# A change to a kernel

A Trainium2 kernel in raw Bass for eight cores. Each change is traced through the code before it is run; then its result is given, and at the end why.

## The inputs

From the reference program:

~~~python
D_MODEL = 1024
BATCH = 4
SEQ = 4096
DEPTH = 1
MIX_WIDTH = D_MODEL
CONV_WIDTH = MIX_WIDTH // 2
CONV_KERNEL = 31
GM_WIDTH = MIX_WIDTH - CONV_WIDTH
GM_HEADS = 8
GM_HEAD_DIM = GM_WIDTH // GM_HEADS
CHUNK = 128
IN_COLS = 2 * CONV_WIDTH + 2 * GM_WIDTH
MEM_LEN = 256
XA_HEADS = 4
XA_HEAD_DIM = D_MODEL // XA_HEADS
FFN_HIDDEN = ((8 * D_MODEL // 3 + 255) // 256) * 256
RMS_EPS = 1e-6
LN_EPS = 1e-5
def setup_inputs(seed: int = 0) -> dict:
    key = jax.random.key(seed)
    ks = jax.random.split(key, 24)
    f32 = jnp.float32
    def nrm(k, shape, scale):
        return jax.random.normal(k, shape, f32) * scale
    def gain(k, n):
        return jnp.ones((n,), f32) + 0.05 * jax.random.normal(k, (n,), f32)
    return {
        "x": nrm(ks[0], (BATCH, SEQ, D_MODEL), 1.0),
        "mem": nrm(ks[1], (BATCH, MEM_LEN, D_MODEL), 1.0),
        "norm_mix_g": gain(ks[2], D_MODEL),
        "w_in": nrm(ks[3], (D_MODEL, IN_COLS), D_MODEL ** -0.5),
        "b_in": nrm(ks[4], (IN_COLS,), 0.02),
        "conv_w": nrm(ks[5], (CONV_KERNEL, CONV_WIDTH), CONV_KERNEL ** -0.5),
        "conv_b": nrm(ks[6], (CONV_WIDTH,), 0.02),
        "conv_ln_g": gain(ks[7], CONV_WIDTH),
        "conv_ln_b": nrm(ks[8], (CONV_WIDTH,), 0.02),
        "gm_ln_g": gain(ks[9], GM_WIDTH),
        "gm_ln_b": nrm(ks[10], (GM_WIDTH,), 0.02),
        "gm_w_s": nrm(ks[11], (GM_HEADS, CHUNK, CHUNK), CHUNK ** -0.5),
        "gm_b_s": jnp.ones((GM_HEADS, CHUNK), f32) + 0.1 * jax.random.normal(ks[12], (GM_HEADS, CHUNK), f32),
        "w_out": nrm(ks[13], (MIX_WIDTH, D_MODEL), MIX_WIDTH ** -0.5),
        "norm_xa_g": gain(ks[14], D_MODEL),
        "mem_norm_g": gain(ks[15], D_MODEL),
        "xa_wq": nrm(ks[16], (D_MODEL, D_MODEL), D_MODEL ** -0.5),
        "xa_wkv": nrm(ks[17], (D_MODEL, 2 * D_MODEL), D_MODEL ** -0.5),
        "xa_wo": nrm(ks[18], (D_MODEL, D_MODEL), D_MODEL ** -0.5),
        "norm_ffn_g": gain(ks[19], D_MODEL),
        "ffn_w_gate_up": nrm(ks[20], (D_MODEL, 2 * FFN_HIDDEN), D_MODEL ** -0.5),
        "ffn_w_down": nrm(ks[21], (FFN_HIDDEN, D_MODEL), FFN_HIDDEN ** -0.5),
        "final_norm_g": gain(ks[22], D_MODEL),
    }
~~~

## The kernel

This version passes the check below. Parts that the changes do not touch are left out, as marked.

~~~python
import numpy as np
import concourse.bass as bass
import concourse.mybir as mybir
from concourse.bass_utils import run_bass_kernel_spmd
F32 = mybir.dt.float32
BF16 = mybir.dt.bfloat16
AF = mybir.ActivationFunctionType
ALU = mybir.AluOpType
NCORES = 8
D = 1024
TOK = 2048
NSUB = TOK // 128
# ... lines 13 to 30 left out
class Flag:
    def __init__(self, nc, name, tables):
        self.sem = nc.alloc_semaphore(name)
# ... lines 34 to 37 left out
    def hit(self, *key):
        self.n += 1
        self.at[key] = self.n
        return 1
    def count(self, *key):
        return self.known.get(key, 1)
class Bank:
    def __init__(self, nc, i, half):
        self.half = half
        self.t = half[:, (i % 4) * 512:(i % 4 + 1) * 512]
        self.full = nc.alloc_semaphore("bank%d_full" % i)
        self.out = nc.alloc_semaphore("bank%d_out" % i)
        self.n = 0
    def f32(self, n=512):
        return self.t[:, 0:n]
    def b16(self):
        return self.t.bitcast(BF16)
class Ring:
# ... lines 56 to 59 left out
    def take(self, *key):
        b = self.banks[self.i % len(self.banks)]
        self.i += 1
        self.where[key] = (b, b.n)
        b.n += 1
        return self.where[key]
    def take4(self, *key):
        self.i = (self.i + 3) // 4 * 4
        return [self.take(*key, j) for j in range(4)]
    def find(self, *key):
        return self.where[key]
class Ctx:
    pass
def rows1(k, g):
    return k.hs1[g % 2] if g < 4 else k.hs1w[(g - 4) % 8]
def rows_landed(eng, k, n):
    eng.wait_ge(k.tr_hs[n % 4], 16 * (n // 4 + 1))
def early3(g):
    return (g + 6 - NSUB,) if NSUB - 6 <= g < NSUB - 2 else ()
def weights_landed(eng, k, g):
    eng.wait_ge(k.tr_P[g % 2], 16 * (g // 2 + 1))
KB = 1024
def declare(nc, tables):
    k = Ctx()
    def din(name, shape):
        return nc.dram_tensor(name, list(shape), F32, kind="ExternalInput").ap()
    k.x_d = din("x", [TOK, D])
    k.xh_d = din("xh", [32, D])
    k.mem_d = din("mem", [MEM, D])
    k.w_in_d = din("w_in", [D, 2048])
    k.w_out_d = din("w_out", [D, D])
    k.wqT_d = din("wqT", [D, D])
    k.wkv_d = din("xa_wkv", [D, 2 * D])
    k.wo_d = din("xa_wo", [D, D])
    k.wgu_d = din("ffn_w_gate_up", [D, 2 * HID])
    k.wd_d = din("ffn_w_down", [HID, D])
    k.g_mix_d = din("norm_mix_g", [D])
    k.g_xa_d = din("norm_xa_g", [D])
    k.g_ffn_d = din("norm_ffn_g", [D])
    k.g_fin_d = din("final_norm_g", [D])
    k.g_mem_d = din("mem_norm_g", [D])
    k.bv_d = din("bv", [512])
# ... lines 102 to 114 stand in the diff
    k.ld_tz = [load("tz%d" % i) for i in range(3)]
    k.ld_win01 = [load("windows_of_three_tiles_%d" % g) for g in range(2)]
    k.ld_win2 = [[load("windows%d_%d" % (i, g)) for g in range(2)] for i in range(4)]
    k.ld_wout = load("wout")
    k.ld_wk, k.ld_wv, k.ld_wq, k.ld_wo = load("wk"), load("wv"), load("wq"), load("wo")
    k.ld_msb, k.ld_gbm, k.ld_gb2, k.ld_gb3, k.ld_gbf = (load(n) for n in ("msb", "gbm", "gb2", "gb3", "gbf"))
    k.ld_wg = [load("wg%d" % i) for i in range(4)]
    k.ld_wu = [load("wu%d" % i) for i in range(4)]
    k.ld_wd = [load("wd%d" % i) for i in range(4)]
    k.st_out = [nc.alloc_semaphore("st_out%d" % i) for i in range(4)]
# ... lines 125 to 135 stand in the diff
    k.aT = flag("glu_transposed")
    k.y, k.ysq = flag("conv_plus_bias"), flag("conv_squared")
    k.gv, k.bn, k.mv = flag("gelu_v"), flag("v_partial_moments"), flag("v_moments")
    k.lnv, k.rsv, k.vh = flag("v_log_variance"), flag("v_rstd"), flag("v_normal")
    k.lmean, k.lln, k.lrstd = flag("ln_mean"), flag("ln_log_variance"), flag("ln_rstd")
    k.sub, k.tt, k.app = flag("ln_centred"), flag("ln_scaled"), flag("ln_applied")
    k.subp = flag("ln_centred_by_pool")
    k.mixg = flag("mix_gm")
    k.mx, k.ex, k.rc, k.pn = flag("row_maximum"), flag("exponentials"), flag("one_over_sum"), flag("attention_rows")
    k.yo = flag("output_rows")
    k.half = flag("half_mean_square")
    halves = [nc.alloc_psum_tensor("ps%s" % n, [128, 2048], F32) for n in "AB"]
    k.banks = [Bank(nc, i, halves[i // 4]) for i in range(8)]
    k.r1 = Ring(k.banks)
    k.r2 = Ring(k.banks)
    k.rs, k.ro, k.rb = Ring(k.banks[0:4]), Ring(k.banks[4:8]), Ring(k.banks[4:8])
    def tile(name, at, shape, dt):
        size = int(np.prod(shape[1:])) * (4 if dt == F32 else 2)
        assert at + size <= 229368 and at % 32 == 0, (name, at)
        return nc.alloc_sbuf_tensor_at("sb_" + name, list(shape), dt, offset=at)
    k.h = tile("h", 16512, [128, NSUB, D], F32)
    p = 16512 + 64 * KB
    k.identb = tile("identb", p, [128, 128], BF16)
    k.ones_b = tile("ones_b", p + 256, [128, 128], BF16)
    k.vec = tile("vec", p + 512, [128, 40], F32)
    k.stat_t = tile("stat", p + 672, [128, 4, NSUB], F32)
    k.lnr_t = tile("lnr", p + 928, [128, 4, NSUB], F32)
    k.rstd_t = tile("rstd", p + 1184, [128, 4, NSUB], F32)
# ... lines 164 to 166 left out
    k.lnv_t = [tile("lnv%d" % i, p + 1760 + 32 * i, [128, 4], F32) for i in range(2)]
    k.rsv_t = [tile("rsv%d" % i, p + 1824 + 32 * i, [128, 4], F32) for i in range(2)]
    SM = p + 1888
    R0 = SM + 192
    R1, R2, R3, R4, R5 = R0 + 32 * KB, R0 + 48 * KB, R0 + 64 * KB, R0 + 72 * KB, R0 + 104 * KB
    R6 = R5 + 16 * KB + 256
    k.hnT1 = tile("hnT1", R0, [128, 8, TOK], BF16)
    k.w_uv = tile("w_uv", R1, [128, 8, D], BF16)
    k.w_glu = tile("w_glu", R2, [128, 8, D], BF16)
    k.tc = tile("tc", R3, [128, 2, 32, 2, 32], BF16)
    k.tbd_t = [tile("tbd%d" % i, at, [128, 32, 2, 64], BF16) for i, at in enumerate((R4, R4 + 8 * KB, R6))]
    k.tbd_t.append(k.tbd_t[0])
# ... lines 179 to 185 stand in the diff
    k.junk1 = tile("junk1", R6, [128, D], BF16)
    k.hs1 = [tile("hs1_%d" % i, R6 + 2 * KB + 2 * KB * i, [128, D], BF16) for i in range(2)]
    k.hs1w = [tile("hs1w%d" % i, R1 + 2 * KB * i, [128, D], BF16) for i in range(8)]
# ... lines 189 to 194 stand in the diff
    k.bv = tile("bv", R6 + 18 * KB + 512, [128, 512], F32)
    k.sigh_t = tile("sigh", R6 + 20 * KB + 512, [128, 4, 32], BF16)
    k.ah_t = tile("ah", R6 + 20 * KB + 768, [128, 4, 32], BF16)
    k.ytmp = [tile("ytmp%d" % i, R6 + 10 * KB + 2 * KB * i, [128, 512], F32) for i in range(2)]
    k.gz = [tile("gz%d" % i, R6 + 6 * KB + 2 * KB * i, [128, 512], F32) for i in range(2)]
    k.gv_t = tile("gv", R3, [128, 8, 512], BF16)
    k.u_t = tile("u", R6 + 10 * KB, [128, 4, 512], BF16)
    k.tgm = [tile("tgm%d" % i, R6 + 2 * KB + 2 * KB * i, [128, 512], F32) for i in range(2)]
    k.w_out = tile("w_out", R4, [128, 8, D], BF16)
    k.gm_t = tile("gm", R4 + 16 * KB, [128, 4, TOK], BF16)
    k.ysq_t = [tile("ysq%d" % i, R2 + 4 * KB * i, [128, 4, 512], BF16) for i in range(2)]
    k.lnm = [tile("ln_mean%d" % i, R2 + 8 * KB + 2 * KB * i, [128, 512], F32) for i in range(2)]
# ... lines 207 to 213 left out
    k.KT = tile("KT", R4 + 44 * KB, [128, 8, MEM], BF16)
# ... lines 215 to 217 left out
    k.gbm = tile("gbm", R6 + 10 * KB, [128, D], F32)
    k.mnT = tile("mnT", R6 + 10 * KB, [128, 8, MEM], BF16)
    k.hs2 = [tile("hs2_%d" % i, R6 + 10 * KB + 2 * KB * i, [128, D], BF16) for i in range(4)]
    k.junk2 = tile("junk2", R6, [128, D], BF16)
    k.gb2 = tile("gb2", R6 + 2 * KB, [128, D], F32)
    k.hnT2 = [tile("hnT2_%d" % i, R4 + 36 * KB + 2 * KB * i, [128, 8, 128], BF16) for i in range(4)]
    k.PT = [tile("PT%d" % i, R4 + 44 * KB + 2 * KB * i, [128, 8, 128], BF16) for i in range(2)]
    k.P = [tile("P%d" % i, R6 + 6 * KB + 2 * KB * i, [128, HEADS, MEM], BF16) for i in range(2)]
# ... lines 226 to 228 left out
    k.wg = [tile("wg0", R4, [128, 8, GMAX * 128], BF16), None]
    k.wu = [tile("wu0", R4 + 12 * KB, [128, 8, GMAX * 128], BF16), None]
    k.wd = [tile("wd0", R4 + 24 * KB, [128, GMAX, D], BF16), None]
# ... lines 232 to 236 left out
    k.gbf = tile("gbf", R6 + 2 * KB, [128, D], F32)
    k.junk3 = k.junk2
    k.hs3 = k.hs2
    k.yb = [tile("yb%d" % j, R4 + 4 * KB * j, [128, D], F32) for j in range(4)]
    k.sgb = [tile("sg%d" % i, R6 + 6 * KB + 2 * KB * i, [128, 512], F32) for i in range(2)]
    k.hmid = [tile("hmid%d" % i, R4 + 36 * KB + 6 * KB * i, [128, GMAX, 512], BF16) for i in range(2)]
    return k
def windows(eng, k, g):
# ... lines 245 to 250 left out
    b, n = k.r1.find("halo")
# ... lines 252 to 256 left out
    eng.wait_ge(k.aT.sem, k.aT.count("halo"))
    block_before(0, 2, 0, last + 1, k.ld_win01[g])
    for c in range(2):
        eng.wait_ge(k.aT.sem, k.aT.count(NT1 - 1, c))
        block_before(c, 1, last + 1, 64, k.ld_win2[c][g])
        own_block(c, 1, last, 64, k.ld_win2[c][g])
    b, n = k.r1.find("glu", NT1 - 1, "a", 3)
    eng.wait_ge(b.full, n + 1)
    for c in range(2, 4):
        eng.wait_ge(k.aT.sem, k.aT.count(NT1 - 1, c))
        block_before(c, 1, 0, 64, k.ld_win2[c][g])
        own_block(c, 1, 0, 64, k.ld_win2[c][g])
# ... lines 269 to 277 stand in the diff
    rows(4)
    rows(5)
# ... lines 280 to 288 stand in the diff
        sp.wait_ge(b.full, n + 1)
    sp.dma_start(out=k.msb[:], in_=k.mem_d.rearrange("(c p) n -> p c n", p=128)).then_inc(k.ld_msb, 16)
    sp.wait_ge(k.mixg.sem, k.mixg.count(NT1 - 1, 3))
    sp.dma_start(out=k.gbm[:], in_=k.g_mem_d.partition_broadcast(128)).then_inc(k.ld_gbm, 16)
    sp.dma_start(out=k.gb2[:], in_=k.g_xa_d.partition_broadcast(128)).then_inc(k.ld_gb2, 16)
    def rows_transposed2(g):
        sp.wait_ge(k.hs.sem, k.hs.count(1, g))
        if g >= 4:
            for hf in range(2):
                b, n = k.rs.find("S", g - 4, hf)
                sp.wait_ge(b.full, n + 1)
        sp.dma_start_transpose(out=k.hnT2[g % 4][:], in_=k.hs2[(g + 2) % 4][:]).then_inc(k.tr_hs[g % 4], 16)
    def rows_transposed3(g):
        sp.wait_ge(k.hs.sem, k.hs.count(2, g))
        sp.dma_start_transpose(out=k.hnT3[:, :, g * 128:(g + 1) * 128],
                               in_=k.hs3[(g + 2) % 4][:]).then_inc(k.tr_hs[g % 4], 16)
    def weights_transposed(g):
        sp.wait_ge(k.pn.sem, k.pn.count(g))
        if g >= 2:
            for hf in range(2):
                b, n = k.ro.find("O", g - 2, hf)
                sp.wait_ge(b.full, n + 1)
        sp.dma_start_transpose(out=k.PT[g % 2][:],
# ... lines 312 to 315 left out
    for g in range(NSUB):
        if g + 1 < NSUB:
            weights_transposed(g + 1)
        if g == 0:
            for hf in range(2):
                b, n = k.rb.find("B", 7, hf)
                sp.wait_ge(b.full, n + 1)
            sp.dma_start(out=k.gb3[:], in_=k.g_ffn_d.partition_broadcast(128)).then_inc(k.ld_gb3, 16)
        if g + 4 < NSUB:
# ... lines 325 to 327 left out
        if g + 5 == NSUB:
            sp.dma_start(out=k.gbf[:], in_=k.g_fin_d.partition_broadcast(128)).then_inc(k.ld_gbf, 16)
    for g in range(4, NSUB):
        rows_transposed3(g)
    for g in range(NSUB - 1):
        sp.wait_ge(k.yo.sem, k.yo.count(g))
        sp.dma_start(out=k.out_d[g * 128:(g + 1) * 128, :], in_=k.yb[g % 4][:]).then_inc(k.st_out[g % 4], 16)
    g = NSUB - 1
    for hf in range(2):
        sp.wait_ge(k.yo.sem, k.yo.count(g, hf))
        sp.dma_start(out=k.out_d[g * 128:(g + 1) * 128, hf * 512:(hf + 1) * 512],
                     in_=k.yb[g % 4][:, hf * 512:(hf + 1) * 512]).then_inc(k.st_last, 16)
    for j in range(4):
        sp.wait_ge(k.st_out[j], 16 * (NSUB // 4 - (j == 3)))
    sp.wait_ge(k.st_last, 32)
# ... lines 343 to 364 left out
def pool_program(pool, k):
    w_in_v = k.w_in_d.rearrange("(k p) n -> p k n", p=128)
    pool.dma_start(out=k.identb[:], in_=k.ident_d).then_inc(k.ld_ident, 16)
    def rows(g):
        pool.dma_start(out=k.h[:, g, :], in_=k.x_d[g * 128:(g + 1) * 128, :]).then_inc(k.ld_x[g], 16)
    for i in range(4):
        pool.dma_start(out=k.w_glu[:, 2 * i:2 * i + 2, :], in_=w_in_v[:, 2 * i:2 * i + 2, 0:D]).then_inc(k.ld_win["q%d" % i], 16)
    for g in range(8, 12):
        rows(g)
    pool.dma_start(out=k.xhalo[0:32, :], in_=k.xh_d).then_inc(k.ld_xh, 16)
    for g in range(12, NSUB):
        rows(g)
    pool.dma_start(out=k.tc[:], in_=k.tz_d[:, 0:2]).then_inc(k.ld_tz[0], 16)
    pool.dma_start(out=k.wst_f[:], in_=k.wst_d).then_inc(k.ld_wst, 16)
    pool.dma_start(out=k.mask_f[:], in_=k.mask_d).then_inc(k.ld_mask, 16)
    pool.dma_start(out=k.kc_t[:], in_=k.bs_d).then_inc(k.ld_bs, 16)
    pool.dma_start(out=k.bv[:], in_=k.bv_d.partition_broadcast(128)).then_inc(k.ld_bv, 16)
# ... lines 382 to 400 stand in the diff
    pool.wait_ge(k.hsx.sem, k.hsx.count("gained"))
    pool.memset(k.tbd_t[2][:].rearrange("p r c t -> p (r c t)").bitcast(F32), 0.0).then_inc(k.zero.sem, k.zero.hit(2))
    pool.wait_ge(k.tbd.sem, k.tbd.count(1, 3))
    pool.dma_start(out=k.tc[:, 1], in_=k.tz_d[:, 3]).then_inc(k.ld_tz[2], 16)
    windows(pool, k, 1)
    for j in range(4):
        b, n = k.r1.find("C", 3, j)
        pool.wait_ge(b.full, n + 1)
    pool.dma_start(out=k.w_out[:], in_=k.w_out_d.rearrange("(k p) n -> p k n", p=128)).then_inc(k.ld_wout, 16)
    def conv_squares(t):
        pool.wait_ge(k.y.sem, k.y.count(3, t))
        if t >= 2:
            b, n = k.r1.find("Eq", t - 2)
            pool.wait_ge(b.full, n + 1)
        for c in range(4):
            src = k.yT[:, c, 32 + 512 * t:32 + 512 * (t + 1)]
            i = pool.tensor_tensor(out=k.ysq_t[t % 2][:, c, :], in0=src, in1=src, op=ALU.mult)
            i.then_inc(k.ysq.sem, k.ysq.hit(t, c))
    def mixed(t):
        for c in range(4):
            b, n = k.r1.find("mix", t, c)
            pool.wait_ge(b.out, n + 1)
            b, n = k.r1.find("u", t, c)
            pool.wait_ge(b.out, n + 1)
            i = pool.tensor_tensor(out=k.gm_t[:, c, 512 * t:512 * (t + 1)], in0=k.tgm[c % 2][:], in1=k.u_t[:, c, :],
                                   op=ALU.mult)
# ... lines 427 to 432 left out
    b, n = k.r1.find("u", 1, 3)
    pool.wait_ge(b.full, n + 1)
    for c in range(4):
        i = pool.tensor_tensor(out=k.t1[c][:], in0=k.yT[:, c, 32:32 + 512], in1=k.lnm[0][:], op=ALU.subtract)
# ... lines 437 to 440 left out
    b, n = k.r1.find("u", NT1 - 1, 3)
# ... lines 442 to 450 left out
    for hf in range(2):
        b, n = k.r1.find("W", NT1 - 1, 3, hf)
        pool.wait_ge(b.full, n + 1)
    load_first_group(pool, k)
    for hf in range(2):
        b, n = k.ro.find("O", NSUB - 1, hf)
        pool.wait_ge(b.full, n + 1)
    rows_landed(pool, k, 16 + NSUB - 1)
    load_group(pool, k, 1)
    for gi in (2, 3):
        b, n = k.r2.find("DN", (gi - 2) * NT2 + NT2 - 1, 3, 1)
        pool.wait_ge(b.full, n + 1)
        load_group(pool, k, gi)
def pe_program(pe, k):
# ... lines 465 to 471 left out
    def transposes(ring, key, src):
        transposes_in(ring.take(*key), src)
    def transposes_in(taken, src):
# ... lines 475 to 478 left out
        for c in range(len(src)):
            i = pe.transpose(out=pv[:, c * 128:(c + 1) * 128], in_=src[c], identity=k.identb[:])
        i.then_inc(b.full, 1)
    def made(ring, *key):
        b, n = ring.find(*key)
        pe.wait_ge(b.out, n + 1)
    def rows(hs):
        return [hs[:, c * 128:(c + 1) * 128] for c in range(8)]
    def A1(t, s):
        g = 4 * t + s
        pe.wait_ge(k.hs.sem, k.hs.count(0, g))
        transposes(k.r1, ("A1", g), rows(rows1(k, g)))
    def hn1(q, t):
        return k.hnT1[:, q, 512 * t:512 * (t + 1)]
    def glu_first():
        early = [k.r1.take("A1", 4 + s) for s in range(2)]
        six = []
        for c in range(3):
            for nm, c0 in (("g", 512), ("a", 0)):
                b, n = k.r1.take("glu", 0, nm, c)
                if n:
                    pe.wait_ge(b.out, n)
                six.append((b, c0 + c * 128))
        for q in range(8):
            if q == 6:
                for s in range(2):
                    pe.wait_ge(k.hs.sem, k.hs.count(0, 4 + s))
                    transposes_in(early[s], rows(rows1(k, 4 + s)))
            if q % 2 == 0:
                pe.wait_ge(k.ld_win["q%d" % (q // 2)], 16)
# ... lines 509 to 515 left out
    def glu_gate(t, c):
        b, n = k.r1.take("glu", t, "g", c)
        group(b, n, b.f32(), [(k.w_glu[:, q, 512 + c * 128:512 + (c + 1) * 128], hn1(q, t)) for q in range(8)])
    def glu_value(t, c):
        b, n = k.r1.take("glu", t, "a", c)
        group(b, n, b.f32(), [(k.w_glu[:, q, c * 128:(c + 1) * 128], hn1(q, t)) for q in range(8)])
    def halo():
        made(k.r1, "halo")
        for nm, c0 in (("g", 512), ("a", 0)):
            b, n = k.r1.take("haloglu", nm)
            if n:
                pe.wait_ge(b.out, n)
            for c in range(4):
                for q in range(8):
                    i = pe.matmul(b.t[:, c * 32:(c + 1) * 32], lhsT=k.w_glu[:, q, c0 + c * 128:c0 + (c + 1) * 128],
# ... lines 531 to 544 stand in the diff
            glu_gate(t, c)
            if t == 0:
                A1(1, 2)
# ... lines 548 to 553 stand in the diff
                if n:
                    pe.wait_ge(b.out, n)
                pv = b.b16()
                for q in range(8):
                    i = pe.transpose(out=pv[:, q * 32:(q + 1) * 32], in_=k.hsh[0:32, q * 128:(q + 1) * 128],
                                     identity=k.identb[0:32, 0:32])
                i.then_inc(b.full, 1)
            if t == 2 and c == 2:
                halo()
            if t == 3 and c == 0:
                pe.wait_ge(k.ones.sem, 1)
                pe.wait_ge(k.wsT.sem, k.wsT.count())
                b, n = k.r1.take("rowsum")
                if n:
                    pe.wait_ge(b.out, n)
                for hd in range(8):
                    i = pe.matmul(b.t[(hd % 2) * 64:(hd % 2 + 1) * 64, (hd // 2) * 128:(hd // 2 + 1) * 128],
                                  lhsT=k.ones_b[:, 0:64], rhs=k.wsT_t[:, hd, :], start=True, stop=True)
                i.then_inc(b.full, 1)
    for ch in range(4):
        four = k.r1.take4("C", ch)
# ... lines 575 to 581 stand in the diff
        for r in range(32):
            b, n = four[r // 8]
            for g in range(2):
                i = pe.matmul(b.half[64 * g:64 * g + 64, r * 64:(r + 1) * 64], lhsT=k.tbd_t[ch][:, r, g, :],
                              rhs=k.win[ch // 2][:, ch % 2, g, :, r], start=True, stop=True)
            if r % 8 == 7:
                i.then_inc(b.full, 1)
    def v(t):
        for s in range(4):
            b, n = k.r1.take("v", t, s)
            at = 512 * t + 128 * s
            group(b, n, b.f32(), [(k.hnT1[:, q, at:at + 128], k.w_uv[:, q, 512:1024]) for q in range(8)])
    def u(t):
        for c in range(4):
            b, n = k.r1.take("u", t, c)
            group(b, n, b.f32(), [(k.w_uv[:, q, c * 128:(c + 1) * 128], hn1(q, t)) for q in range(8)])
    def mix(t):
# ... lines 599 to 602 left out
        for s in range(4):
            b, n = four[s]
            pe.wait_ge(k.vh.sem, k.vh.count(t, s))
            for hd in range(8):
                i = pe.matmul(b.t[(hd % 2) * 64:(hd % 2 + 1) * 64, (hd // 2) * 128:(hd // 2 + 1) * 128],
                              lhsT=k.gv_t[:, 4 * (t % 2) + s, hd * 64:(hd + 1) * 64], rhs=k.wsT_t[:, hd, :],
                              start=True, stop=True)
            i.then_inc(b.full, 1)
    def conv_sums(t):
        pe.wait_ge(k.y.sem, k.y.count(3, t))
        b, n = k.r1.take("Es", t)
        group(b, n, b.f32(), [(k.ones_b[:], k.yT[:, c, 32 + 512 * t:32 + 512 * (t + 1)]) for c in range(4)])
        pe.wait_ge(k.ysq.sem, k.ysq.count(t, 3))
        b, n = k.r1.take("Eq", t)
        group(b, n, b.f32(), [(k.ones_b[:], k.ysq_t[t % 2][:, c, :]) for c in range(4)])
    def project(t, s):
# ... lines 619 to 622 left out
        for hf in range(2):
            b, n = k.r1.take("W", t, s, hf)
            group(b, n, b.f32(), [(k.yT[:, q, 32 + at:32 + at + 128] if q < 4 else k.gm_t[:, q - 4, at:at + 128],
                                   k.w_out[:, q, hf * 512:(hf + 1) * 512]) for q in range(8)])
    for ch in (2, 3):
        for j in range(4):
            made(k.r1, "C", ch, j)
        if ch == 2:
            pe.wait_ge(k.ld_win["uv0"], 16)
            pe.wait_ge(k.ld_win["uv1"], 16)
# ... lines 633 to 659 left out
    for s in range(4):
        project(3, s)
        if s == 1:
            for mc in range(2):
                pe.wait_ge(k.hs.sem, k.hs.count("mem", mc))
# ... lines 665 to 667 left out
    def memory(nm, w):
        for j in range(4):
            b, n = k.r2.take(nm, j)
# ... lines 671 to 677 left out
    def gate_up(i, c):
        gi, t = STEPS[i]
        bi = gi % 2
        for nm, w in (("G", k.wg[bi]), ("U", k.wu[bi])):
            b, n = k.r2.take(nm, i, c)
# ... lines 683 to 687 left out
    for q in range(8):
        for hf in range(2):
# ... lines 690 to 692 left out
            b, n = k.r2.take("A", q, hf)
# ... lines 694 to 701 left out
    def scores(g):
        rows_landed(pe, k, g)
        for hf in range(2):
            b, n = k.rs.take("S", g, hf)
            group(b, n, b.f32(), [(k.hnT2[g % 4][:, q, :], k.A_t[:, q, hf * 512:(hf + 1) * 512]) for q in range(8)])
    def output(g):
        weights_landed(pe, k, g)
        for hf in range(2):
            b, n = k.ro.take("O", g, hf)
# ... lines 711 to 714 left out
        for hf in range(2):
# ... lines 716 to 721 left out
    for j in range(8):
        hd, mc = j // 2, j % 2
        for hf in range(2):
            b, n = k.rb.take("B", j, hf)
            group(b, n, b.f32(), [(k.VT[:, 2 * hd + i, mc * 128:(mc + 1) * 128],
                                   k.wo[:, 2 * hd + i, hf * 512:(hf + 1) * 512]) for i in range(2)])
    for g in range(NSUB):
        if g + 2 < NSUB:
# ... lines 730 to 734 left out
        if g + 1 == NSUB:
# ... lines 736 to 743 left out
    for i, (gi, t) in enumerate(STEPS):
# ... lines 745 to 750 left out
        for s in range(4):
            for hf in range(2):
                b, n = k.r2.take("DN", i, s, hf)
# ... lines 754 to 764 left out
def act_program(act, k):
    def bias(i):
        return k.vec[:, i:i + 1]
    def full(ring, *key):
        b, n = ring.find(*key)
        act.wait_ge(b.full, n + 1)
        return b
    def out(ring, *key):
        b, n = ring.find(*key)
        act.wait_ge(b.out, n + 1)
# ... lines 775 to 818 left out
    act.wait_ge(k.ld_vec, 16)
# ... lines 820 to 830 left out
    i = act.activation(out=k.junk1[0:32, :], in_=k.xhalo[0:32, :], func=AF.Square, accum_out=k.stath[0:32, 0:1])
    i.then_inc(k.stat.sem, k.stat.hit("halo"))
    finish_h(0, 1, "halo", 32)
    for t in range(2, NT1):
        for c in range(4):
            sigmoid(t, c)
            if t == 2 and c == 2:
                b = full(k.r1, "haloglu", "g")
                for j in range(4):
                    i = act.activation(out=k.sigh_t[:, j, :], in_=b.t[:, j * 32:(j + 1) * 32], func=AF.Sigmoid,
                                       bias=bias(4 + j))
                    if j < 3:
# ... lines 843 to 848 stand in the diff
            i = act.activation(out=k.yT[:, ch, 32 + 512 * t:32 + 512 * (t + 1)], in_=k.ytmp[(4 * ch + t) % 2][:],
                               func=AF.Identity, bias=bias(16 + ch))
            i.then_inc(k.y.sem, k.y.hit(ch, t))
    def gelu_v(t):
        for s in range(4):
            out(k.r1, "v", t, s)
            if t >= 2:
                full(k.r1, "mix", t - 2, s)
            elif t == 0 and s == 0:
                act.wait_ge(k.tbd.sem, k.tbd.count(3, 3))
            i = act.activation(out=k.gv_t[:, 4 * (t % 2) + s, :], in_=k.gz[s % 2][:], func=AF.Gelu_apprx_tanh)
            i.then_inc(k.gv.sem, k.gv.hit(t, s))
# ... lines 861 to 878 left out
    def ln_moments(t):
# ... lines 880 to 884 left out
        i = act.activation(out=k.lnm[t % 2][:], in_=b.f32(), func=AF.Copy, scale=1.0 / 512)
# ... lines 886 to 944 left out
    for mc in range(2):
        b = full(k.r1, "mem", mc)
        i = act.activation(out=k.mnT[:, :, mc * 128:(mc + 1) * 128], in_=b.b16().rearrange("p (c t) -> p c t", c=8),
                           func=AF.Copy)
# ... lines 949 to 951 left out
    for j in range(4):
        b = full(k.r2, "KT", j)
        i = act.activation(out=k.KT[:, 2 * j:2 * j + 2, :], in_=b.f32().rearrange("p (c m) -> p c m", c=2), func=AF.Copy)
        i.then_inc(b.out, 1)
    for q in range(8):
        b = full(k.r2, "A", q, 0)
        act.activation(out=k.A_t[:, q, 0:512], in_=b.f32(), func=AF.Copy, scale=SCALE).then_inc(b.out, 1)
    def exponentials(g):
        for hd in range(HEADS):
            b, n = k.rs.find("S", g, hd // 2)
# ... lines 962 to 978 left out
    for j in range(8):
        b = full(k.rb, "B", j, 0)
        act.activation(out=k.B_t[:, j, 0:512], in_=b.f32(), func=AF.Copy).then_inc(b.out, 1)
    exponentials(1)
    for g in range(NSUB):
        if g + 2 < NSUB:
# ... lines 985 to 998 left out
    def last_row_stats():
        g = NSUB - 1
# ... lines 1001 to 1005 left out
        i = act.activation(out=k.stath[:, 1:2], in_=k.stath[:, 0:1], func=AF.Copy, scale=1.0 / D, bias=RMS_EPS)
# ... lines 1007 to 1036 left out
            finish(3, 4 * t + 3, 4 * t + 4)
        elif gi == 3 and t + 1 < NT2:
            last_stats(4 * t + 3)
            finish(3, 4 * t + 2, 4 * t + 4)
    last_row_stats()
def dve_program(dve, k):
    def bias(i):
        return k.vec[:, i:i + 1]
    def full(ring, *key):
        b, n = ring.find(*key)
        dve.wait_ge(b.full, n + 1)
        return b
# ... lines 1049 to 1055 stand in the diff
            full(k.r1, "A1", g - 2)
        elif g >= 12:
            full(k.r1, "A1", g - 8)
        i = dve.scalar_tensor_tensor(out=rows1(k, g)[:], in0=k.h[:, g, :], scalar=k.rstd_t[:, 0, g:g + 1],
                                     in1=k.gb1[:], op0=ALU.mult, op1=ALU.mult)
        i.then_inc(k.hs.sem, k.hs.hit(0, g))
    def transposed1(g):
        b = full(k.r1, "A1", g)
        i = dve.tensor_copy(out=k.hnT1[:, :, g * 128:(g + 1) * 128].bitcast(F32),
                            in_=b.f32().rearrange("p (c t) -> p c t", c=8))
        i.then_inc(b.out, 1)
    def glu(t, c):
# ... lines 1068 to 1073 left out
        i = dve.scalar_tensor_tensor(out=k.a_t[c % 2][:], in0=b.f32(), scalar=bias(c), in1=k.sig_t[c % 2][:],
                                     op0=ALU.add, op1=ALU.mult)
# ... lines 1076 to 1084 left out
    def halo_glu():
# ... lines 1086 to 1088 left out
        for c in range(4):
            i = dve.scalar_tensor_tensor(out=k.ah_t[:, c, :], in0=b.t[:, c * 32:(c + 1) * 32], scalar=bias(c),
                                         in1=k.sigh_t[:, c, :], op0=ALU.add, op1=ALU.mult)
# ... lines 1092 to 1097 left out
        i = dve.tensor_scalar(out=k.ah_t[:], in0=k.ah_t[:], scalar1=k.vec[:, 36:37], scalar2=None, op0=ALU.mult)
# ... lines 1099 to 1102 left out
    def expand(ch):
        for q in range(4):
            if q > 0:
                dve.wait_ge(k.tbd.sem, k.tbd.count(ch, q - 1))
            t0 = 32 * (q % 2)
            i = dve.tensor_copy(out=k.tbd_t[ch][32 * q:32 * q + 32, :, :, t0:t0 + 32],
                                in_=k.tc[32 * q:32 * q + 32, ch % 2, :, :, :])
            i.then_inc(k.tbd.sem, k.tbd.hit(ch, q))
# ... lines 1111 to 1121 left out
    transposed1(5)
    dve.wait_ge(k.ld_vec, 16)
    scaled1(6)
    scaled1(7)
    glu(0, 0)
    transposed1(6)
    glu(0, 1)
    transposed1(7)
    glu(0, 2)
    glu(0, 3)
    for t in range(1, NT1):
        for c in range(4):
# ... lines 1134 to 1159 stand in the diff
                for j in range(4):
                    i = dve.scalar_tensor_tensor(out=k.kc_t[:, j, :], in0=b.t[:, j * 128:(j + 1) * 128],
                                                 scalar=bias(32 + j), in1=k.kc_t[:, j, :], op0=ALU.mult, op1=ALU.add)
                    if j < 3:
                        i.then_inc(k.kc.sem, k.kc.hit(j))
                    else:
                        i.then_inc(b.out, 1)
    dve.wait_ge(k.aT.sem, k.aT.count(NT1 - 1, 3))
    for ch in range(4):
        for t in range(NT1):
            if t == 0:
                for j in range(4):
                    b = full(k.r1, "C", ch, j)
            m = 4 * ch + t
            if m >= 2:
                dve.wait_ge(k.y.sem, k.y.count((m - 2) // 4, (m - 2) % 4))
            b, n = k.r1.find("C", ch, t)
# ... lines 1177 to 1179 left out
        if ch == 0:
            dve.wait_ge(k.ld_tz[2], 16)
            expand(3)
    def v_rows(t):
        for s in range(4):
# ... lines 1185 to 1189 left out
            i = dve.tensor_tensor(out=k.gz[s % 2][:], in0=b.f32(), in1=k.bv[:], op=ALU.add)
# ... lines 1191 to 1204 left out
    def v_normal(t):
        dve.wait_ge(k.rsv.sem, k.rsv.count(t))
        for s in range(4):
            gv = k.gv_t[:, 4 * (t % 2) + s, :]
            i = dve.tensor_scalar(out=gv, in0=gv, scalar1=k.mv_t[t % 2][:, s, 0:1], scalar2=k.rsv_t[t % 2][:, s:s + 1],
                                  op0=ALU.subtract, op1=ALU.mult)
            i.then_inc(k.vh.sem, k.vh.hit(t, s))
    def mixed(t):
        for j in range(4):
            full(k.r1, "mix", t, j)
        for c in range(4):
            b, n = k.r1.find("mix", t, c)
# ... lines 1217 to 1220 left out
            i = dve.scalar_tensor_tensor(out=k.tgm[c % 2][:].rearrange("p (s t) -> p s t", s=4),
                                         in0=b.half[:].rearrange("p (s c t) -> p c s t", s=4, c=4)[:, c],
                                         scalar=bias(28 + c),
                                         in1=k.kc_t[:, c, :].unsqueeze(1).broadcast_to([128, 4, 128]),
                                         op0=ALU.mult, op1=ALU.add)
            i.then_inc(b.out, 1)
    def variance(t):
        b = full(k.r1, "Eq", t)
        out(k.r1, "Es", t)
        i = dve.scalar_tensor_tensor(out=k.lns[t % 2][:], in0=b.f32(), scalar=1.0 / 512, in1=k.lns[t % 2][:],
                                     op0=ALU.mult, op1=ALU.subtract)
        i.then_inc(b.out, 1)
    def ln_scale(t):
        dve.wait_ge(k.lmean.sem, k.lmean.count(t))
        for c in range(4):
            if t > 0:
                dve.wait_ge(k.app.sem, k.app.count(t - 1, c))
                i = dve.tensor_tensor(out=k.t1[c][:], in0=k.yT[:, c, 32 + 512 * t:32 + 512 * (t + 1)],
                                      in1=k.lnm[t % 2][:], op=ALU.subtract)
# ... lines 1240 to 1246 left out
            i = dve.tensor_tensor(out=k.t1[c][:], in0=k.t1[c][:], in1=k.lns[t % 2][:], op=ALU.mult)
# ... lines 1248 to 1257 left out
    def scaled2(g):
# ... lines 1259 to 1265 left out
        i = dve.scalar_tensor_tensor(out=k.hs2[(g + 2) % 4][:], in0=k.h[:, g, :], scalar=k.rstd_t[:, 1, g:g + 1],
                                     in1=k.gb2[:], op0=ALU.mult, op1=ALU.mult)
        i.then_inc(k.hs.sem, k.hs.hit(1, g))
    dve.wait_ge(k.ld_bv, 16)
# ... lines 1270 to 1295 left out
    for mc in range(2):
        i = dve.scalar_tensor_tensor(out=k.hs2[mc + 2][:], in0=k.msb[:, mc, :], scalar=k.stath[:, 10 + mc:11 + mc],
                                     in1=k.gbm[:], op0=ALU.mult, op1=ALU.mult)
        i.then_inc(k.hs.sem, k.hs.hit("mem", mc))
# ... lines 1300 to 1303 left out
    for q in range(8):
        b = full(k.r2, "A", q, 1)
        i = dve.tensor_scalar(out=k.A_t[:, q, 512:1024], in0=b.f32(), scalar1=SCALE, scalar2=None, op0=ALU.mult)
# ... lines 1307 to 1314 left out
        for hf in range(2):
# ... lines 1316 to 1321 left out
    def normal(g):
# ... lines 1323 to 1330 left out
        for hd in range(HEADS):
            p = k.P[g % 2][:, hd, :]
            i = dve.tensor_scalar(out=p, in0=p, scalar1=k.rden_t[g % 2][:, hd:hd + 1], scalar2=None, op0=ALU.mult)
            i.then_inc(k.pn.sem, k.pn.hit(g) if hd == HEADS - 1 else k.pn.hit(g, hd))
    def scaled3(g):
# ... lines 1336 to 1339 left out
        i = dve.scalar_tensor_tensor(out=k.hs3[(g + 2) % 4][:], in0=k.h[:, g, :], scalar=k.rstd_t[:, 2, g:g + 1],
                                     in1=k.gb3[:], op0=ALU.mult, op1=ALU.mult)
        i.then_inc(k.hs.sem, k.hs.hit(2, g))
# ... lines 1343 to 1349 left out
    for g in range(NSUB):
        if g + 1 < NSUB:
            normal(g + 1)
        if g + 4 < NSUB:
            scaled2(g + 4)
        if g + 2 < NSUB:
            maxima(g + 2)
        for hf in range(2):
# ... lines 1358 to 1361 left out
    def hidden(i, c):
# ... lines 1363 to 1365 left out
        dve.tensor_tensor(out=k.hmid[i % 2][:, c, :], in0=b.f32(), in1=k.sgb[m % 2][:], op=ALU.mult).then_inc(b.out, 1)
    def rows_out(g):
        dve.wait_ge(k.rstd.sem, k.rstd.count(3, g + 1 if g >= NSUB - 6 else g // 2 * 2 + 2))
        if g >= 4:
            dve.wait_ge(k.st_out[g % 4], 16 * (g // 4))
        i = dve.scalar_tensor_tensor(out=k.yb[g % 4][:], in0=k.h[:, g, :], scalar=k.rstd_t[:, 3, g:g + 1], in1=k.gbf[:],
                                     op0=ALU.mult, op1=ALU.mult)
        i.then_inc(k.yo.sem, k.yo.hit(g))
    def last_row_out():
        g = NSUB - 1
        dve.wait_ge(k.rstd.sem, k.rstd.count(3, g + 1))
        dve.wait_ge(k.st_out[g % 4], 16 * (g // 4))
        for hf in range(2):
            half = slice(hf * 512, (hf + 1) * 512)
            i = dve.scalar_tensor_tensor(out=k.yb[g % 4][:, half], in0=k.h[:, g, half], scalar=k.rstd_t[:, 3, g:g + 1],
                                         in1=k.gbf[:, half], op0=ALU.mult, op1=ALU.mult)
# ... lines 1382 to 1388 left out
    for g in range(12, NSUB):
# ... lines 1390 to 1406 left out
    rows_out(NSUB - 2)
# ... lines 1408 to 1421 left out
def make_in_maps(inputs):
    f = lambda a: np.ascontiguousarray(np.asarray(a, dtype=np.float32))
# ... lines 1424 to 1429 left out
    def pp(v):
        return np.ascontiguousarray(v.reshape(-1, 128).T)
    vec_base = np.concatenate([pp(b_in), pp(f(inputs["conv_b"])), pp(f(inputs["conv_ln_g"])),
                               pp(f(inputs["conv_ln_b"])), pp(f(inputs["gm_ln_g"])), pp(f(inputs["gm_ln_b"]))],
                              axis=1)
    conv_w = f(inputs["conv_w"])
    blocks = np.zeros((512, 2, 32, 32), np.float32)
    for t in range(32):
        for s in range(32):
            if t < s:
                blocks[:, 0, s, t] = conv_w[s - t - 2] if s - t >= 2 else 0.0
            if 0 <= t - s < KCONV:
                blocks[:, 1, s, t] = conv_w[KCONV - 1 + s - t]
    tz = np.ascontiguousarray(blocks.reshape(4, 2, 2, 32, 2, 32, 32).transpose(4, 2, 5, 0, 3, 1, 6).reshape(128, 4, 32, 2, 32))
# ... lines 1444 to 1451 stand in the diff
    ident = np.eye(128, dtype=np.float32)
    shared = {k: f(inputs[k]) for k in ("w_in", "w_out", "xa_wkv", "xa_wo", "ffn_w_gate_up", "ffn_w_down",
                                        "norm_mix_g", "norm_xa_g", "norm_ffn_g", "final_norm_g", "mem_norm_g")}
    shared.update(tz=tz, wqT=np.ascontiguousarray(f(inputs["xa_wq"]).T), bv=np.ascontiguousarray(b_in[1536:2048]), wst=wst, maskT=maskT, bs_rep=bs_rep, ident=ident)
    in_maps = []
    for core in range(NCORES):
        b, part = divmod(core, per_b)
        t0 = part * TOK
        xs = x[b, t0:t0 + TOK]
        if t0 == 0:
            xh = np.zeros((32, D), np.float32)
            flag = 0.0
        else:
            xh = x[b, t0 - 32:t0]
            flag = 1.0
        vec = np.zeros((128, 40), np.float32)
        vec[:, :36] = vec_base
        vec[:, 36] = flag
        m = dict(shared)
        m.update(x=np.ascontiguousarray(xs), xh=np.ascontiguousarray(xh), mem=mem[b], vec=vec)
        in_maps.append(m)
    return in_maps, (B, SEQ, per_b)
def kernel(**inputs):
# ... lines 1475 to 1477 left out
    out = np.empty((B, SEQ, D), np.float32)
# ... lines 1479 to 1482 left out
~~~

## The check

Each version is built for the chip and then run in the instruction-level simulator with its race detector on. The run must end, and the outputs must be finite and agree with the reference within bounds. A version can fail by a data race, a semaphore race, a deadlock, NaN or inf, wrong values, a read of memory that it has not written, or a refusal by the build. The simulator fills memory that was never written with NaN and refuses most reads of bytes that still belong to an earlier tile.

## Change 1, to the kernel above

~~~diff
--- before.py
+++ after.py
@@ -102,13 +102,14 @@
     k.vec_d = din("vec", [128, 40])
     k.tz_d = din("tz", [128, 4, 32, 2, 32])
     k.wst_d = din("wst", [128, 8, 128])
-    k.mask_d = din("maskT", [128, 8, 128])
+    k.mask_d = din("maskT", [128, 128])
     k.bs_d = din("bs_rep", [128, 4, 128])
     k.ident_d = din("ident", [128, 128])
     k.out_d = nc.dram_tensor("out", [TOK, D], F32, kind="ExternalOutput").ap()
     def load(name):
         return nc.alloc_semaphore("ld_" + name)
-    k.ld_ident, k.ld_vec, k.ld_gb1, k.ld_bs, k.ld_bv = (load(n) for n in ("ident", "vec", "gb1", "bs", "bv"))
+    k.ld_g8 = load("g8")
+    k.ld_ident, k.ld_vec, k.ld_bs, k.ld_bv = (load(n) for n in ("ident", "vec", "bs", "bv"))
     k.ld_x = [load("x%d" % g) for g in range(NSUB)]
     k.ld_xh, k.ld_wst, k.ld_mask = load("xh"), load("wst"), load("mask")
     k.ld_win = {n: load("win_" + n) for n in ("q0", "q1", "q2", "q3", "uv0", "uv1")}
@@ -125,11 +126,13 @@
     k.st_last = nc.alloc_semaphore("st_last")
     k.tr_hs = [nc.alloc_semaphore("tr_hs%d" % i) for i in range(4)]
     k.tr_P = [nc.alloc_semaphore("tr_P%d" % i) for i in range(2)]
-    k.tr_x = [nc.alloc_semaphore("tr_x%d" % i) for i in range(8)]
+    k.tr_x = [nc.alloc_semaphore("tr_x%d" % i) for i in range(4)]
     def flag(name):
         return Flag(nc, name, tables)
     k.ones, k.wsT, k.kc = flag("ones_made"), flag("wsT_made"), flag("kc_made")
     k.zero, k.tbd = flag("toeplitz_zeroed"), flag("toeplitz_spread")
+    k.gsplit = flag("gain_split")
+    k.tbda = flag("third_toeplitz_spread")
     k.stat, k.lnr, k.rstd = flag("sum_of_squares"), flag("log_mean_square"), flag("rstd_ready")
     k.hs, k.hsx = flag("scaled_rows"), flag("halo_scaled_rows")
     k.sigh, k.axh = flag("halo_sigmoid"), flag("halo_glu")
@@ -179,7 +182,7 @@
     k.win = [tile("win%d" % i, at, [128, 2, 2, 64, 32], BF16) for i, at in enumerate((R4 + 16 * KB, R2))]
     k.xhalo = tile("xhalo", R4 + 16 * KB, [128, D], F32)
     k.wst_f = tile("wst_f", R4 + 20 * KB, [128, 8, 128], F32)
-    k.mask_f = tile("mask_f", R4 + 24 * KB, [128, 8, 128], F32)
+    k.mask_f = tile("mask_f", R4 + 24 * KB, [128, 128], F32)
     k.hsh = tile("hsh", R4 + 28 * KB, [128, D], BF16)
     k.aTT = tile("aTT", R5, [128, 4, 65, 32], BF16)
     k.yT = tile("yT", R5, [128, 4, 65 * 32], BF16)
@@ -189,6 +192,10 @@
     k.gb1 = tile("gb1", R6 + 6 * KB, [128, D], F32)
     k.sig_t = [tile("sig%d" % i, R6 + 10 * KB + KB * i, [128, 512], BF16) for i in range(2)]
     k.a_t = [tile("a%d" % i, R6 + 12 * KB + KB * i, [128, 512], BF16) for i in range(2)]
+    k.g8 = tile("g8", R6 + 12 * KB, [128, 128], F32)
+    k.g8r = [tile("g8r%d" % i, R6 + 12 * KB + 512 * (i + 1), [128, 128], F32) for i in range(2)]
+    k.g8b = [tile("g8b%d" % i, R6 + 13 * KB + 512 + 256 * i, [128, 128], BF16) for i in range(2)]
+    k.g8b.append(tile("g8b2", R6 + 10 * KB, [128, 128], BF16))
     k.hnTh = tile("hnTh", R6 + 14 * KB, [128, 8, 32], BF16)
     k.wsT_t = tile("wsT", R6 + 14 * KB + 512, [128, 8, 128], BF16)
     k.kc_t = tile("kc", R6 + 16 * KB + 512, [128, 4, 128], F32)
@@ -269,9 +276,9 @@
 def sync_program(sp, k):
     def rows(g):
         sp.dma_start(out=k.h[:, g, :], in_=k.x_d[g * 128:(g + 1) * 128, :]).then_inc(k.ld_x[g], 16)
+    sp.dma_start(out=k.g8[0:8, :], in_=k.g_mix_d.rearrange("(j t) -> j t", j=8)).then_inc(k.ld_g8, 16)
     rows(0)
     rows(1)
-    sp.dma_start(out=k.gb1[:], in_=k.g_mix_d.partition_broadcast(128)).then_inc(k.ld_gb1, 16)
     rows(2)
     rows(3)
     sp.dma_start(out=k.vec[:], in_=k.vec_d).then_inc(k.ld_vec, 16)
@@ -280,9 +287,9 @@
     sp.wait_ge(k.ld_win["q1"], 16)
     rows(6)
     rows(7)
-    for g in range(8, NSUB):
+    for g in range(12, NSUB):
         sp.wait_ge(k.hs.sem, k.hs.count(0, g))
-        sp.dma_start_transpose(out=k.hnT1[:, :, g * 128:(g + 1) * 128], in_=rows1(k, g)[:]).then_inc(k.tr_x[g - 8], 16)
+        sp.dma_start_transpose(out=k.hnT1[:, :, g * 128:(g + 1) * 128], in_=rows1(k, g)[:]).then_inc(k.tr_x[g - 12], 16)
     windows(sp, k, 0)
     for j in range(4):
         b, n = k.r1.find("mix", NT1 - 1, j)
@@ -382,19 +389,20 @@
     for i in range(2):
         pool.memset(k.tbd_t[i][:].rearrange("p r c t -> p (r c t)").bitcast(F32), 0.0).then_inc(k.zero.sem, k.zero.hit(i))
     pool.memset(k.ones_b[:], 1.0).then_inc(k.ones.sem, k.ones.hit())
-    for i in range(4):
-        pool.wait_ge(k.tr_x[i], 16)
+    for g in range(8, 12):
+        b, n = k.r1.find("A1", g)
+        pool.wait_ge(b.full, n + 1)
     pool.dma_start(out=k.w_uv[:, 4:8, :], in_=w_in_v[:, 4:8, 1024:2048]).then_inc(k.ld_win["uv1"], 16)
     pool.wait_ge(k.tbd.sem, k.tbd.count(0, 3))
     pool.dma_start(out=k.tc[:, 0], in_=k.tz_d[:, 2]).then_inc(k.ld_tz[1], 16)
     pool.wait_ge(k.rstd.sem, k.rstd.count("halo"))
-    pool.wait_ge(k.ld_gb1, 16)
+    pool.wait_ge(k.hs.sem, k.hs.count(0, 0))
     i = pool.tensor_scalar(out=k.xhalo[0:32, :], in0=k.xhalo[0:32, :], scalar1=k.stath[0:32, 8:9], scalar2=None, op0=ALU.mult)
     i.then_inc(k.hsx.sem, k.hsx.hit("scaled"))
     pool.wait_ge(k.hsx.sem, k.hsx.count("scaled"))
     i = pool.tensor_tensor(out=k.hsh[0:32, :], in0=k.xhalo[0:32, :], in1=k.gb1[0:32, :], op=ALU.mult)
     i.then_inc(k.hsx.sem, k.hsx.hit("gained"))
-    for i in range(4, 8):
+    for i in range(4):
         pool.wait_ge(k.tr_x[i], 16)
     pool.dma_start(out=k.w_uv[:, 0:4, :], in_=w_in_v[:, 0:4, 1024:2048]).then_inc(k.ld_win["uv0"], 16)
     pool.wait_ge(k.hs.sem, k.hs.count(0, NSUB - 1))
@@ -531,14 +539,22 @@
                                   rhs=k.hnTh[:, q, :], start=(q == 0), stop=(q == 7))
             i.then_inc(b.full, 1)
     pe.wait_ge(k.ld_ident, 16)
+    pe.wait_ge(k.gsplit.sem, k.gsplit.count(2))
+    for hf in range(2):
+        b, n = k.r1.take("gain", hf)
+        for j in range(4):
+            sel = k.identb[0:8, 4 * hf + j:4 * hf + j + 1].broadcast_to([8, 128])
+            for m in range(3):
+                i = pe.matmul(b.t[:, j * 128:(j + 1) * 128], lhsT=sel, rhs=k.g8b[m][0:8, :], start=(m == 0), stop=(m == 2))
+        i.then_inc(b.full, 1)
     for s in range(4):
         A1(0, s)
     for t in range(NT1):
         for s in range(4):
-            if t < 2:
+            if t < 3:
                 made(k.r1, "A1", 4 * t + s)
             else:
-                pe.wait_ge(k.tr_x[4 * t + s - 8], 16)
+                pe.wait_ge(k.tr_x[s], 16)
         if t == 0:
             glu_first()
         for c in range(3 if t == 0 else 0, 4):
@@ -548,6 +564,9 @@
             glu_value(t, c)
             if t == 0:
                 A1(1, 3)
+            if t == 1 and c in (1, 2):
+                A1(2, 2 * c - 2)
+                A1(2, 2 * c - 1)
             if t == 2 and c == 1:
                 pe.wait_ge(k.hsx.sem, k.hsx.count("gained"))
                 b, n = k.r1.take("halo")
@@ -575,7 +594,10 @@
         for b, n in four:
             if n:
                 pe.wait_ge(b.out, n)
-        pe.wait_ge(k.tbd.sem, k.tbd.count(ch, 3))
+        if ch == 2:
+            pe.wait_ge(k.tbda.sem, k.tbda.count(3))
+        else:
+            pe.wait_ge(k.tbd.sem, k.tbd.count(ch, 3))
         for g in range(2):
             pe.wait_ge(k.ld_win01[g], 32)
             pe.wait_ge(k.ld_win2[ch][g], 32)
@@ -843,6 +865,16 @@
                         i.then_inc(k.sigh.sem, k.sigh.hit(j))
                     else:
                         i.then_inc(b.out, 1)
+            if t == 3:
+                if c == 0:
+                    act.wait_ge(k.ld_tz[1], 16)
+                    act.wait_ge(k.zero.sem, k.zero.count(2))
+                else:
+                    act.wait_ge(k.tbda.sem, k.tbda.count(c - 1))
+                t0 = 32 * (c % 2)
+                i = act.activation(out=k.tbd_t[2][32 * c:32 * c + 32, :, :, t0:t0 + 32], in_=k.tc[32 * c:32 * c + 32, 0, :, :, :],
+                                   func=AF.Copy)
+                i.then_inc(k.tbda.sem, k.tbda.hit(c))
     for ch in range(4):
         for t in range(NT1):
             out(k.r1, "C", ch, t)
@@ -1049,7 +1081,23 @@
     def out(ring, *key):
         b, n = ring.find(*key)
         dve.wait_ge(b.out, n + 1)
-    dve.wait_ge(k.ld_gb1, 16)
+    dve.wait_ge(k.ld_g8, 16)
+    for m in range(3):
+        src = k.g8 if m == 0 else k.g8r[m - 1]
+        if m > 0:
+            dve.wait_ge(k.gsplit.sem, k.gsplit.count("rest", m))
+        i = dve.tensor_copy(out=k.g8b[m][0:8, :], in_=src[0:8, :])
+        i.then_inc(k.gsplit.sem, k.gsplit.hit(m))
+        if m < 2:
+            dve.wait_ge(k.gsplit.sem, k.gsplit.count(m))
+            i = dve.tensor_tensor(out=k.g8r[m][0:8, :], in0=src[0:8, :], in1=k.g8b[m][0:8, :], op=ALU.subtract)
+            i.then_inc(k.gsplit.sem, k.gsplit.hit("rest", m + 1))
+    for hf in range(2):
+        b = full(k.r1, "gain", hf)
+        i = dve.tensor_copy(out=k.gb1[:, hf * 512:(hf + 1) * 512], in_=b.f32())
+        i.then_inc(b.out, 1)
+    for hf in range(2):
+        out(k.r1, "gain", hf)
     def scaled1(g):
         dve.wait_ge(k.rstd.sem, k.rstd.count(0, g + 1 if g in (2, 3, 6, 7) else g // 2 * 2 + 2 if g < 8 else g // 4 * 4 + 4))
         if g in (2, 3):
@@ -1134,26 +1182,26 @@
             if c < 2 and t + 1 < NT1:
                 scaled1(4 * t + 4 + 2 * c)
                 scaled1(4 * t + 5 + 2 * c)
+            if t == 1 and c >= 2:
+                transposed1(4 + 2 * c)
+                transposed1(5 + 2 * c)
             glu(t, c)
-            if t == 1 and c == 3:
+            if t == 2 and c == 3:
                 dve.wait_ge(k.ld_tz[0], 16)
                 dve.wait_ge(k.zero.sem, k.zero.count(0))
                 expand(0)
+            if t == 3 and c == 0:
+                dve.wait_ge(k.zero.sem, k.zero.count(1))
+                expand(1)
             if t == 2 and c == 1:
                 halo_transposed()
-                dve.wait_ge(k.zero.sem, k.zero.count(1))
-                expand(1)
-            if t == 1 and c == 2:
                 dve.wait_ge(k.ld_wst, 16)
                 dve.wait_ge(k.ld_mask, 16)
-                i = dve.tensor_tensor(out=k.wsT_t[:], in0=k.wst_f[:], in1=k.mask_f[:], op=ALU.mult)
+                i = dve.tensor_tensor(out=k.wsT_t[:], in0=k.wst_f[:], in1=k.mask_f[:].unsqueeze(1).broadcast_to([128, 8, 128]),
+                                      op=ALU.mult)
                 i.then_inc(k.wsT.sem, k.wsT.hit())
             if t == 2 and c == 2:
                 halo_glu()
-            if t == 3 and c == 0:
-                dve.wait_ge(k.ld_tz[1], 16)
-                dve.wait_ge(k.zero.sem, k.zero.count(2))
-                expand(2)
             if t == 3 and c == 1:
                 dve.wait_ge(k.ld_bs, 16)
                 b = full(k.r1, "rowsum")
@@ -1444,8 +1492,7 @@
     w_s = f(inputs["gm_w_s"])
     wst = np.ascontiguousarray(w_s.transpose(2, 0, 1))
     sidx = np.arange(128)
-    maskT = np.ascontiguousarray(
-        np.broadcast_to((sidx[:, None] <= sidx[None, :]).astype(np.float32)[:, None, :], (128, 8, 128)))
+    maskT = np.ascontiguousarray((sidx[:, None] <= sidx[None, :]).astype(np.float32))
     b_s = f(inputs["gm_b_s"])
     bs_rows = np.repeat(b_s, 64, axis=0).reshape(4, 128, 128).transpose(1, 0, 2)
     bs_rep = np.ascontiguousarray(bs_rows)
~~~

### Trace

**Step 1. The hunks in order.**
- Declarations: `maskT` becomes [128,128]; `ld_gb1` goes; `ld_g8` comes.
- `tr_x` shrinks from 8 to 4; flags `gsplit` and `tbda` are added.
- `mask_f` becomes [128,128]; tiles `g8`, `g8r[2]`, `g8b[3]` are placed at R6+10 KB and R6+12 to 14 KB.
- SP: loads `g8` [8,128] instead of broadcasting `gb1`; DMA transposes now cover g = 12..15 only.
- Pool: waits `A1` full for g = 8..11 before `uv1`; `hs(0,0)` replaces `ld_gb1`; `tr_x[0..3]` gates `uv0`.
- PE: two `gain` banks from `r1`, `A1(2,*)` at t=1, and a `tbda` wait for ch=2.
- ACT: spreads `tbd_t[2]` at t=3. DVE: splits the gain, copies `gb1`, adds `transposed1(8..11)`, moves `expand(0)` to t=2 c=3 and `expand(1)` to t=3 c=0, drops `expand(2)`, and moves `wsT` to t=2 c=1.
- Host: `maskT` loses its broadcast.

**Step 2. Gain split on DVE.** `gsplit` hits run: copy 0 →1, "rest",1 →2, copy 1 →3, "rest",2 →4, copy 2 →5. Each dependent instruction waits on the preceding value (1, 2, 3, 4), and PE waits for `count(2)` = 5. `ld_g8` at 16 orders the DMA. All reads are of [0:8], which the DMA or an earlier DVE instruction wrote. Closed by those waits.

**Step 3. Tile bytes.** `g8` takes 12 KB..+512, `g8r` +512..+1536, `g8b[0]` and `g8b[1]` 13 KB+512..14 KB, and `g8b[2]` 10 KB..+256. These overlay `a_t` and `sig_t[0]`. Could ACT overwrite `g8b[2]` before PE reads it? Sigmoid (0,0) reads a glu bank that PE fills after the gain matmuls, and the Trainium skill states that matmuls complete in program order. The same bank dependency covers `a_t`. No fault.

**Step 4. Gain matmul.** `sel` is column 4hf+j of `identb[0:8]`, repeated 128 times, so K=8, M=128, and every output row is row 4hf+j of the gain. Three terms accumulate with `start=(m == 0)`. The next j's start clears the bank's written bits but not its data, as the Trainium skill's PSUM page states, and column block j is already finished. `gb1[:, hf*512 + j*128 + t]` receives element (4hf+j)*128+t, which is correct.

**Step 5. Bank ring.** Takes run: gain 0,1; A1 0..3 → 2..5; early A1 4,5 → 6,7; six glu → 0..5; g(0,3) → 6; A1 6 → 7; a(0,3) → 0; A1 7 → 1. At t=1: c0 → 2,3; c1 → 4,5; A1 8,9 → 6,7; c2 → 0,1; A1 10,11 → 2,3; c3 → 4,5. Does A1 11 in bank 3 block DVE? It needs a(1,0) drained, and `glu(1,0)` precedes `transposed1(8)` on DVE. A1 8 in bank 6 needs g(0,3) drained by ACT. g(2,0) in bank 6 needs `transposed1(8)`, run at t=1 c=2. No cycle appears through t=2 c=0.

**Step 6. `hs1w` against `w_uv`.** Slot (g-4)%8 puts g = 8..11 in slots 4..7, which are `w_uv[:, 4:8]`. The `uv1` load follows `A1` full for all four. Slots 0..3 hold g = 12..15 last, and `tr_x[0..3]` gates `uv0`. Covered.

**Step 7. The moved `expand(0)`: who waits for it?** Pool's order is: `uv1`; `pool.wait_ge(k.tbd.sem, k.tbd.count(0, 3))`; the `tc` DMA; rstd "halo"; `hs(0,0)`; the scale; the product that hits "gained". `tbd` is incremented only inside `expand`, and `expand(0)` comes first, so `count(0,3)` is 4. Pool therefore cannot reach "gained" until DVE has finished `expand(0)`, now at `if t == 2 and c == 3` and after `glu(2, 3)`.

**Step 8. Who waits for "gained"?** PE, at `if t == 2 and c == 1`, executes `pe.wait_ge(k.hsx.sem, k.hsx.count("gained"))`. Scaled is hit 1 and gained is hit 2, both from Pool. PE stops there, before the matmuls of (2,"g",2), (2,"a",2) and (2,"a",3).

**Step 9. Can DVE still reach t=2 c=3?** At t=2 c=1 DVE issues `halo_transposed()`, whose body is left out. Even with that set aside, `glu(2,2)` and `glu(2,3)` read PSUM banks that PE fills only after its halo wait. DVE cannot pass them before PE moves.

The cycle is: PE waits for Pool's "gained"; Pool waits for `tbd` = 4; DVE must first pass the glu values of t=2 c=2 and c=3, which wait for PE. In the earlier version `expand(0)` sat at t=1 c=3, before the halo point, so the cycle was open. No other engine increments `tbd`, since ACT's new spreads hit `tbda`. Nothing printed breaks the loop.

**Step 10. Remaining places.** `wsT` at t=2 c=1 reads the mask through a [128,8,128] broadcast that matches the host's new shape. ACT's `tbda` chain waits on `ld_tz[1]`, which Pool issues after the same `tbd` wait, so it too would stall. PE's ch=2 wait on `tbda.count(3)` matches four hits.

**Step 11. Weighing.** The gain path, the tile overlays and the bank order hold. The Pool–DVE–PE cycle lies in queue order and semaphore values, so it occurs on every schedule. No earlier fault was found. The forecast is a deadlock around the halo at t=2.

Verdict before the run: it deadlocks (chance of passing: 3 in 100).

### Result

The version deadlocked.

~~~text
DeadlockException: Deadlock detected!
simulate(): machine quiescent with 5 timeline(s) still parked — deadlock:
  Core 0: PE waits for PL, PL waits for DVE, DVE waits for PE.
  Core 0: PE is stuck at I-506 (EventSemaphore, just before kernel.py:577): halo_scaled_rows (Sem191) is 0 and must be >= 2. PL I-8048 (TensorScalarPtr, kernel.py:400) would add 1, but comes 4 instructions after I-8044, where PL is stuck; 1 more instruction would add to it.
  Core 0: PL is stuck at I-8044 (EventSemaphore, just before kernel.py:397): toeplitz_spread (Sem184) is 0 and must be >= 4. DVE I-6573 (TensorCopy, kernel.py:1156) would add 1, but comes 31 instructions after I-6542, where DVE is stuck; 11 more instructions would add to it.
  Core 0: DVE is stuck at I-6542 (EventSemaphore, just before kernel.py:1131): bank2_full (Sem221) is 4 and must be >= 5. PE I-515 (Matmult, kernel.py:577) would add 1, but comes 9 instructions after I-506, where PE is stuck; 63 more instructions would add to it.
  Core 0: ACT is stuck at I-5431 (EventSemaphore, just before kernel.py:825): bank3_full (Sem223) is 4 and must be >= 5. PE I-524 (Matmult, kernel.py:478) would add 1, but comes 18 instructions after I-506, where PE is stuck; 63 more instructions would add to it.
  Core 0: SP is stuck at I-8217 (EventSemaphore, just before kernel.py:256): bank2_full (Sem221) is 4 and must be >= 5. PE I-515 (Matmult, kernel.py:577) would add 1, but comes 9 instructions after I-506, where PE is stuck; 63 more instructions would add to it.
~~~

## Trying a fix

Steps 7 to 9 found it: PE I-506 wants `halo_scaled_rows` 2, PL I-8044 wants `toeplitz_spread` 4, DVE I-6542 wants `bank2_full` 5, the halo's own transposes. The repair moves Pool's wait and `tc` load behind "gained", since `expand(0)` must stay where change 1 put it.

~~~diff
--- before.py
+++ after.py
@@ -394,6 +394,4 @@
         pool.wait_ge(b.full, n + 1)
     pool.dma_start(out=k.w_uv[:, 4:8, :], in_=w_in_v[:, 4:8, 1024:2048]).then_inc(k.ld_win["uv1"], 16)
-    pool.wait_ge(k.tbd.sem, k.tbd.count(0, 3))
-    pool.dma_start(out=k.tc[:, 0], in_=k.tz_d[:, 2]).then_inc(k.ld_tz[1], 16)
     pool.wait_ge(k.rstd.sem, k.rstd.count("halo"))
     pool.wait_ge(k.hs.sem, k.hs.count(0, 0))
@@ -409,4 +407,6 @@
     pool.wait_ge(k.hsx.sem, k.hsx.count("gained"))
     pool.memset(k.tbd_t[2][:].rearrange("p r c t -> p (r c t)").bitcast(F32), 0.0).then_inc(k.zero.sem, k.zero.hit(2))
+    pool.wait_ge(k.tbd.sem, k.tbd.count(0, 3))
+    pool.dma_start(out=k.tc[:, 0], in_=k.tz_d[:, 2]).then_inc(k.ld_tz[1], 16)
     pool.wait_ge(k.tbd.sem, k.tbd.count(1, 3))
     pool.dma_start(out=k.tc[:, 1], in_=k.tz_d[:, 3]).then_inc(k.ld_tz[2], 16)
~~~

Pool reaches "gained" with no wait on `tbd`, so PE, then DVE, pass the halo and `expand(0)` runs. ACT's waits at t=3 need only `expand(0)`, the `tc` load and the memset, none of which needs ACT's later work. The `tc` load still follows the reads of slot 0 at `tbd` = 4. No count or byte moves. The risk is a hidden race around the moved `wsT` product and `win`, or in left-out lines; it looks small. Chance of passing: 86 in 100.

The patched version passed the check.

The run confirms that the deadlock is gone and that nothing hidden behind it failed; the patched version was not run on a chip. This cures the fault. It gives up the early `tc` load, which now queues behind the `uv0` load and the memset. "need only" leaves out `tr_x[0..3]`, which Pool also passes first. "`expand(0)` must stay" is a choice: putting it back at `t == 1 and c == 3` would also open the cycle.

## Why change 1 failed

The rule that decides the case comes from the code: each engine takes its waits in its own order, so a wait also holds back everything queued behind it. In the kernel before the change the same Pool wait was safe because `expand(0)` came before the halo point.

A chip would hang too (not run); the Trainium skill's page on debugging hangs names unsatisfiable semaphore waits as a cause.

The trace in hindsight. The forecast before the first run was right, and steps 7 to 9 decided it. The recount holds for the `gsplit` values 1 to 5 and for the ring order of step 5, which puts "halo" in bank 2 and (2,"g",2) in bank 3, both as fifth fills.

Step 9 set aside `halo_transposed()`, whose body is left out, and used `glu(2,2)` and `glu(2,3)`. The message places DVE's stop earlier, at the halo bank, so that step's argument was sufficient but not the first block met.

The wait on `ld_tz[1]` in step 10 depends on the same cycle, but in the run ACT did not get that far: it stopped at bank 3, which PE fills after the halo. The patched version keeps the gain split, tile overlays and bank order of steps 2 to 6.

To carry over. When a change moves a producer later on one engine, list every wait on its semaphore on other engines, and check what those queues still owe, behind that wait, directly or through a further engine, to the work the moved producer must now follow.
